# A change to a kernel

A Trainium2 kernel in raw Bass. Each change is traced through the code before it is run; then its result is given, and at the end why.

## The inputs

From the reference program:

~~~python
D_MODEL = 1024
BATCH = 1
SEQ = 1024
DEPTH = 1
DEC_BATCH = 1
DEC_SEQ = 32
PAST_LEN = 512
CHUNK = 64
NORM_EPS = 1e-6
ML_HEADS = 4
ML_HEAD_DIM = 128
ML_WIDTH = ML_HEADS * ML_HEAD_DIM
SWA_HEADS = 8
SWA_KV_HEADS = 2
SWA_GROUP = SWA_HEADS // SWA_KV_HEADS
SWA_HEAD_DIM = 64
SWA_WIDTH = SWA_HEADS * SWA_HEAD_DIM
SWA_KV_WIDTH = SWA_KV_HEADS * SWA_HEAD_DIM
WINDOW = 128
WINDOW_CHUNKS = WINDOW // CHUNK
ROPE_THETA = 500000.0
ROPE_DIM = SWA_HEAD_DIM // 4
MIX_WIDTH = ML_WIDTH + SWA_WIDTH
IN_SPLITS = (ML_WIDTH, 2 * ML_WIDTH, 3 * ML_WIDTH, 4 * ML_WIDTH, 4 * ML_WIDTH + ML_HEADS, 4 * ML_WIDTH + 2 * ML_HEADS, 4 * ML_WIDTH + 2 * ML_HEADS + SWA_WIDTH, 4 * ML_WIDTH + 2 * ML_HEADS + SWA_WIDTH + SWA_KV_WIDTH)
IN_COLS = 4 * ML_WIDTH + 2 * ML_HEADS + SWA_WIDTH + 2 * SWA_KV_WIDTH
PEER_HEADS = 8
N_KEYS = 128
N_EXPERTS = N_KEYS * N_KEYS
PEER_TOPK = 16
PEER_KEY_DIM = 256
PEER_HALF = PEER_KEY_DIM // 2
PEER_BLOCK = 128
~~~

The reference program's inputs, by name, type and shape:

~~~text
x_prompt: float32 [1, 1024, 1024]
x_sample: float32 [1, 32, 1024]
cache_swa_k: float32 [1, 1, 128, 2, 64]
cache_swa_v: float32 [1, 1, 128, 2, 64]
state_mlstm_c: float32 [1, 1, 4, 128, 128]
state_mlstm_n: float32 [1, 1, 4, 128]
state_mlstm_m: float32 [1, 1, 4]
norm_mix_w: float32 [1, 1024]
w_in: float32 [1, 1024, 2824]
mlstm_if_bias: float32 [1, 8]
mlstm_norm_w: float32 [1, 512]
swa_sinks: float32 [1, 8]
w_out: float32 [1, 1024, 1024]
norm_ffn_w: float32 [1, 1024]
peer_w_q: float32 [1, 1024, 2048]
peer_sub_keys_1: float32 [1, 128, 128]
peer_sub_keys_2: float32 [1, 128, 128]
peer_u: float32 [1, 16384, 1024]
peer_v: float32 [1, 16384, 1024]
norm_final_w: float32 [1024]
~~~

## The kernel

This version passes the check below. Parts that the changes do not touch are left out, as marked.

~~~python
from contextlib import ExitStack
import concourse.bass as bass
import numpy as np
from concourse import mybir
F32 = mybir.dt.float32
U32 = mybir.dt.uint32
I32 = mybir.dt.int32
ALU = mybir.AluOpType
ACT = mybir.ActivationFunctionType
AX = mybir.AxisListType
P = 128
D = 1024
DC = D // P
SEQ = 1024
DEC = 32
PAST = 512
MH, MD = 4, 128
MW = MH * MD
QH, KVH, HD = 8, 2, 64
GRP = QH // KVH
WIN = 128
CHUNK = 64
ROT = 8
THETA = 500000.0
COLS = 4 * MW + 2 * MH + QH * HD + 2 * KVH * HD
PH, NK, TOPK = 8, 128, 16
QC = 2 * PH
EPS = 1e-6
BIG = 1e30
LOW = -3.0e38
TILES = 1 + SEQ // P
SAMPLE = TILES - 1
OFF_Q, OFF_K, OFF_O = 0, MW, 2 * MW
OFF_G = 3 * MW
OFF_SQ = OFF_G + 2 * MH
OFF_SK = OFF_SQ + QH * HD
OFF_SV = OFF_SK + KVH * HD
PJ = OFF_SV + KVH * HD
PC = [(c, min(512, COLS - c)) for c in range(0, COLS, 512)]
NC_ = len(PC)
SUB = 32
NU = 5
NV = 7
GROUPS = 2 * (SEQ // SUB + 1)
FIRST = 4
AGAIN = 288
PE_AT = [("qk_transpose", 0, 5), ("gate_sums", 0, 11), ("spread_max", 0, 15), ("products", 0, 21), ("outer", 0, 25),
         ("attn_transpose", 0, 33), ("attn_scores", 0, 37), ("probs_transpose", 0, 46), ("attn_out", 0, 50), ("final_weights", 0, 51),
         ("cat_transpose", 0, 54)]
PE_AT += [("out_proj", i, 58 + i // 2) for i in range(8)] + [("h2_transpose", 0, 69)]
PE_AT += [("query", i, 73 + i) for i in range(16)] + [("score_keys", i, 90 + i) for i in range(4)]
ACT_AT = [("softplus", 0, 7), ("qk_copy", 0, 8), ("decay_matrix", 0, 17), ("decay_weights", 0, 19), ("state_part", 0, 23),
          ("squares", 0, 27), ("order_heads", 0, 31), ("attn_copy", 0, 35), ("softmax_exp", 0, 43), ("probs_copy", 0, 48),
          ("cat_copy", 0, 56), ("norm_root", 0, 65), ("h2_copy", 0, 71)]
ACT_AT += [("query_copy", i, 77 + 4 * i) for i in range(4)]
DVE_AT = [("gates", 0, 5), ("qk_copy", 0, 9), ("running_max", 0, 13), ("decay_args", 0, 17), ("decay_weights", 0, 19),
          ("mlstm_out", 0, 25), ("new_state", 0, 27), ("rotate", 0, 29), ("mlstm_cat", 0, 31), ("attn_copy", 0, 35),
          ("softmax_max", 0, 39), ("softmax_max", 1, 40), ("softmax_args", 0, 41), ("softmax_sum", 0, 46), ("probs_copy", 0, 48),
          ("concat", 0, 52), ("finish", 0, 53), ("cat_copy", 0, 56), ("residual", 0, 63), ("normalise", 0, 67), ("h2_copy", 0, 71)]
EARLY_END = 57
def rows_of(m):
    return DEC if m == SAMPLE else P
def window(m):
    return 8 * TOPK * (m - 1) - 50
def slot_of(m, r):
    if m == 1:
        return -TOPK + r * 94 // 100
    if m == 2:
        return 78 + r * 120 // 100
    if m == 3:
        return 206 + r * 85 // 100 if r < 51 else 262 + (r - 51) * 60 // 100
    if m == 4:
        return 396 + r * 60 // 100
    if m == SAMPLE:
        return window(m) + 16 + r * 106 // 100
    return window(m) + r * 124 // 100
def keep_at(m):
    return 8 * TOPK * m - 52
def project_at(m, c, half):
    return AGAIN + 2 * (((m - FIRST) * NC_ + c) * 2 + half)
def by_slot(table):
    out = {}
    for m in range(1, TILES):
        for s, i, r in table:
            out.setdefault(slot_of(m, r), []).append((s, i, m))
    return out
def by_chunk(table):
    out = {}
    for s, i, r in table:
        if r < EARLY_END:
            out.setdefault(NC_ + r * 16 // EARLY_END, []).append((s, i, 0))
    return out
def program(nc, x_prompt, x_sample, cache_k, cache_v, st_c, st_n, st_m, norm_mix_w, w_in, if_bias, mnorm_w, sinks,
# ... lines 94 to 99 left out
    proj_d = nc.dram_tensor("proj_scratch", (TILES * P, COLS), F32, kind="Internal").ap()
    def x_rows(m):
        return xs_d if m == SAMPLE else xp_d[m * P:(m + 1) * P, :]
    def row0(m):
        return 0 if m == SAMPLE else (m + 1) * P
    with ExitStack() as ctx:
        def sb(name, shape, dt=F32):
            return ctx.enter_context(nc.sbuf_tensor(name, shape, dt))
        def sem(name):
            return ctx.enter_context(nc.semaphore(name))
# ... lines 110 to 137 left out
        rot = sb("rot", [P, 2 * ROT])
# ... lines 139 to 148 left out
        nr1 = sb("nr1", [P, 2, 3])
# ... lines 150 to 188 left out
        po_again = weights[:, tail + D:tail + D + 512]
        stash = pj[:, 0:QC * NK]
        po = [(sc[:, :, :].rearrange("p c k -> p (c k)") if c < 4 else part)[:, c % 4 * 512:c % 4 * 512 + PC[c][1]] for c in range(NC_)]
        first = [pj[:, 0:512], pj[:, 512:1024], vx[:, :, 0:MD], pj[:, 1024:1536], pj[:, 1536:2048], pj[:, 2048:PJ]]
# ... lines 193 to 195 left out
        mx = ctx.enter_context(nc.psum_tensor("mx", [P, 4, 512], F32))
        h2p = ctx.enter_context(nc.psum_tensor("h2p", [P, D], F32))
        acc = ctx.enter_context(nc.psum_tensor("acc", [P, D], F32))
        pbank = [acc[:, c % 2 * 512:c % 2 * 512 + PC[c][1]] for c in range(NC_)]
        pbank_again = [mx[:, 2 + c % 2, 0:PC[c][1]] for c in range(NC_)]
# ... lines 201 to 205 left out
        win_in, x1_in, x1_again_in = [sem(f"win_in{c}") for c in range(NC_)], [sem("x1_in0"), sem("x1_in1")], sem("x1_again_in")
        rms1_ready, rinv1_ready, h1_transposed = sem("rms1_ready"), sem("rinv1_ready"), sem("h1_transposed")
        hT1_act, hT1_dve, chunk_ready = sem("hT1_act"), sem("hT1_dve"), sem("chunk_ready")
        chunk_act, chunk_dve = sem("chunk_act"), sem("chunk_dve")
        proj_out, po_out = [sem(f"proj_out{c}") for c in range(NC_)], sem("po_out")
# ... lines 211 to 213 left out
        p_in, x_in = sem("p_in"), sem("x_in")
# ... lines 215 to 226 left out
        query_ready, qT_ready, keys_scored, sc_ready = sem("query_ready"), sem("qT_ready"), sem("keys_scored"), sem("sc_ready")
# ... lines 228 to 236 left out
        outs_done, st_ready, st_copied, st_out = sem("outs_done"), sem("st_ready"), sem("st_copied"), sem("st_out")
        def copy_probs(eng, half, n):
            copy = eng.copy if half == 0 else eng.tensor_copy
            src = mx[:, 2 * half:2 * half + 2, :].rearrange("p b (h w t) -> p (b h) w t", h=2, w=2)
            dst = pT[:, 4 * half:4 * half + 4, :, :]
            copy(dst[:, :, 0, 0:n], src[:, :, 0, 0:n])
            copy(dst[0:n, :, 1, 0:n], src[0:n, :, 1, 0:n])
        block = ctx.enter_context(nc.Block())
        @block.sync
        def _(sp):
            def load_x1(m):
                if m >= 2:
                    sp.wait_ge(h1_transposed, m - 1)
                    sp.wait_ge(rms1_ready, m - 1)
                sp.dma_start(x1[m % 2][:, :], x_rows(m)).then_inc(x1_in[m % 2], 16)
            def load_x1_again(m):
                if m > FIRST:
                    sp.wait_ge(h1_transposed, m)
                    sp.wait_ge(rms1_ready, m)
                for q in range(P // rows_of(m)):
                    sp.dma_start(x1_again[q * rows_of(m):(q + 1) * rows_of(m), :], x_rows(m)).then_inc(x1_again_in, 16)
            def load_p(m):
                sp.wait_ge(keys_scored, m)
                if m == FIRST:
                    sp.wait_ge(sc_ready, m)
                if m == SAMPLE:
                    sp.wait_ge(outs_done, 16 * 4)
                r, n = row0(m), rows_of(m)
                sp.dma_start(pj[0:n, 0:OFF_O], proj_d[r:r + n, 0:2 * MW]).then_inc(p_in, 16)
                sp.dma_start(vx[0:n, :, 0:MD], proj_d[r:r + n, 2 * MW:3 * MW].rearrange("t (h e) -> t h e", h=MH)).then_inc(p_in, 16)
                sp.dma_start(pj[0:n, OFF_O:PJ], proj_d[r:r + n, 3 * MW:COLS]).then_inc(p_in, 16)
                sp.dma_start(rot[0:n, :], rot_tab[r:r + n, :]).then_inc(p_in, 16)
            def load_x(m):
                if m >= 2:
                    sp.wait_ge(y_out, 16 * (m - 1))
                sp.dma_start(xt[m % 2][0:rows_of(m), :], x_rows(m)).then_inc(x_in, 16)
            def store_y(m):
                sp.wait_ge(y_ready, m + 1)
                r, n = row0(m), rows_of(m)
                sp.dma_start(y[r:r + n, :], xt[m % 2][0:n, :]).then_inc(y_out, 16)
            def store_state(c, n_, m_, count):
                sp.wait_ge(st_copied, count)
                sp.dma_start(c[0, 0].rearrange("h e d -> e h d"), ch[count - 1][:, 0:MW].rearrange("e (h d) -> e h d", h=MH)).then_inc(st_out, 16)
                sp.dma_start(n_[0, 0], ch[count - 1][0:MH, 512:640]).then_inc(st_out, 16)
                sp.dma_start(m_[0, 0].rearrange("(h a) -> h a", a=1), mrow[:, :]).then_inc(st_out, 16)
            def store_proj(m, c):
                sp.wait_ge(chunk_dve if c % 2 else chunk_act, 3 * m + c // 2 + 1)
                c0, w = PC[c]
                r, n = row0(m), rows_of(m)
                sp.dma_start(proj_d[r:r + n, c0:c0 + w], po[c][0:n, :]).then_inc(proj_out[c], 16)
            def load_win(c):
                c0, w = PC[c]
                sp.dma_start(win_s[c], w_in[0, :, c0:c0 + w].rearrange("(k p) c -> p k c", p=P)).then_inc(win_in[c], 16)
            def load_wq(k):
                sp.dma_start(wq_s[:, k:k + 2, :], w_q[0, k * P:(k + 2) * P, :].rearrange("(k p) c -> p k c", p=P)).then_inc(wq_in, 16)
            def load_wout():
                sp.dma_start(wout_s, w_out[0].rearrange("(k p) c -> p k c", p=P)).then_inc(wout_in, 16)
            def project_again():
                load_x1_again(FIRST)
                sp.wait_ge(mixed_ready, FIRST)
                load_win(0)
                load_win(1)
                sp.wait_ge(query_ready, 4 * FIRST)
                for c in range(2, NC_):
                    load_win(c)
                for m in range(FIRST, SAMPLE):
                    load_x1_again(m + 1)
                    for c, (c0, w) in enumerate(PC):
                        sp.wait_ge(chunk_dve if c % 2 else chunk_act, 3 * m + c // 2 + 1)
                        sp.dma_start(proj_d[row0(m):row0(m) + P, c0:c0 + w], po_again[:, 0:w]).then_inc(po_out, 16)
                sp.wait_ge(chunk_ready, NC_ * SAMPLE + 1)
                load_wout()
                load_wq(0)
                load_wq(2)
                sp.wait_ge(chunk_act, 3 * SAMPLE + 1)
                for c, (c0, w) in enumerate(PC):
                    if c == 4:
                        sp.wait_ge(chunk_dve, 3 * SAMPLE + 1)
                        load_wq(4)
                    q = c % 4 * SUB
                    sp.dma_start(proj_d[0:DEC, c0:c0 + w], po_again[q:q + SUB, 0:w]).then_inc(po_out, 16)
                sp.wait_ge(po_out, 16 * NC_ * (TILES - FIRST))
                load_wq(6)
            sp.dma_start(nm8, norm_mix_w[0].rearrange("(k c) -> k c", c=P)).then_inc(nmw_in, 16)
            load_x1(0)
            for c in range(NC_):
# ... lines 323 to 331 left out
            sp.dma_start(ffw[SUB:SUB + DC, :], norm_final_w.rearrange("(k c) -> k c", c=P)).then_inc(const_in, 16)
            sp.dma_start(rot[:, :], rot_tab[row0(0):row0(0) + P, :]).then_inc(const_in, 16)
            for old, new in ((cache_k, ks), (cache_v, vs)):
                sp.dma_start(new[0, 0, 0:WIN - DEC], old[0, 0, DEC:WIN]).then_inc(outs_done, 16)
# ... lines 336 to 343 left out
            for c in range(NC_):
                sp.wait_ge(chunk_ready, NC_ * (FIRST - 1) + c + 1)
                if c == 1:
                    load_wout()
# ... lines 348 to 353 left out
            for m in range(2, TILES):
# ... lines 355 to 370 left out
                load_x(m)
            sp.wait_ge(rope_ready, TILES)
            sp.dma_start(ks[0, 0, WIN - DEC:WIN].rearrange("s g d -> s (g d)"), pj[0:DEC, OFF_SK:OFF_SV]).then_inc(outs_done, 16)
            sp.dma_start(vs[0, 0, WIN - DEC:WIN].rearrange("s g d -> s (g d)"), pj[0:DEC, OFF_SV:PJ]).then_inc(outs_done, 16)
# ... lines 375 to 378 left out
            sp.wait_ge(outs_done, 16 * 6)
            sp.wait_ge(y_out, 16 * TILES)
        @block.gpsimd
        def _(pool):
            for t, v in ((ident, 0.0), (triu, 1.0), (dmask, 0.0), (ones, 1.0), (wmask, 0.0), (ea, 0.0)):
                pool.memset(t[:], v)
            pool.iota(iota_i[:, :], [[1, TOPK]], base=0, channel_multiplier=0)
            pool.drain()
            pool.affine_select(out=ident[:, :], in_=ident[:, :], compare_op=ALU.not_equal, fill=1.0, base=0,
                               pattern=[[-1, P]], channel_multiplier=1)
            for t, fill in ((triu, 0.0), (dmask, BIG)):
                pool.affine_select(out=t[:, :], in_=t[:, :], compare_op=ALU.is_ge, fill=fill, base=0,
                                   pattern=[[1, P]], channel_multiplier=-1)
            pool.memset(wmask[:, 0:WIN], -BIG)
            pool.memset(wmask[0:CHUNK, WIN + CHUNK:], -BIG)
            pool.drain().then_inc(pool_const, 1)
            def gather_u(g, k):
                n = TOPK * g + k
                if k == 0:
                    pool.wait_ge(topk_done, g + 1)
                if n >= NU:
                    pool.wait_ge(u_free, n - NU + 1)
                pool.indirect_dma_start(ring[:, n % NU, :], None, u_d,
                                        bass.IndirectOffsetOnAxis(ap=idx[:, g % 4, k:k + 1], axis=0)).then_inc(u_in[n % NU], 16)
            def gather_v(g, k):
                n = TOPK * g + k
                if n >= NV:
                    pool.wait_ge(v_free, n - NV + 1)
                pool.indirect_dma_start(ring[:, NU + n % NV, :], None, v_d,
                                        bass.IndirectOffsetOnAxis(ap=idx[:, g % 4, k:k + 1], axis=0)).then_inc(v_in[n % NV], 16)
            for k in range(TOPK):
                gather_u(0, k)
            for g in range(GROUPS):
                for k in range(TOPK):
                    if g + 1 < GROUPS:
                        gather_u(g + 1, k)
                    gather_v(g, k)
        @block.scalar
        def _(act):
            S = nc.scalar
            def rms1(m):
                b = m % 2
                if m < FIRST:
                    act.wait_ge(x1_in[b], 16 * (m // 2 + 1))
                    x, junk1 = x1[b], hT1[b]
                else:
                    act.wait_ge(x1_again_in, 16 * (m - FIRST + (1 if m < SAMPLE else 4)))
                    act.wait_ge(query_ready, 4 * FIRST)
                    x, junk1 = x1_again, hT1_again[b]
                if m >= 2:
                    act.wait_ge(chunk_ready, NC_ * (m - 1))
                S.activation(junk1.rearrange("p k t -> p (k t)"), x, ACT.Square, accum_out=nr1[:, b, 0:1])
                act.drain()
                S.activation(nr1[:, b, 1:2], nr1[:, b, 0:1], ACT.Sqrt, scale=1.0 / D, bias=epsc[:, 0:1])
                act.drain().then_inc(rms1_ready, 1)
            def hT1_copy(m):
                n = rows_of(m)
                act.wait_ge(h1_transposed, m + 1)
                act.wait_ge(nmw_ready, 1)
                to, src = (hT1[m % 2], h2p[:, 0:512]) if m < FIRST else (hT1_again[m % 2], mx[:, 0, :])
                for k in range(4):
                    S.activation(to[:, k, 0:n], src[:, k * P:k * P + n], ACT.Copy, scale=nmw[:, k:k + 1])
                act.drain().then_inc(hT1_act, 1)
            def chunk_copy(m, c):
                act.wait_ge(chunk_ready, NC_ * m + c + 1)
                act.wait_ge(rinv1_ready, m + 1)
                scale = nr1[:, m % 2, 2:3]
                if m >= FIRST:
                    if m > FIRST or c > 0:
                        act.wait_ge(po_out, 16 * (NC_ * (m - FIRST) + c))
                    if m == SAMPLE:
                        S.activation(po_again[:, :], mx[:, 2, :], ACT.Copy, scale=scale)
                    else:
                        S.activation(po_again[:, 0:PC[c][1]], pbank_again[c], ACT.Copy, scale=scale)
                else:
                    if m >= 2:
                        act.wait_ge(proj_out[c], 16 * (m - 1))
                    if m == 0 and c == 2:
                        S.activation(first[c], pbank[c].rearrange("p (h e) -> p h e", h=MH), ACT.Copy, scale=scale)
                    else:
                        S.activation(first[c] if m == 0 else po[c], pbank[c], ACT.Copy, scale=scale)
                act.drain().then_inc(chunk_act, 1)
            early = by_chunk(ACT_AT)
            def proj_tile(m):
                if m < FIRST - 1:
                    rms1(m + 1)
                for c in range(NC_):
                    if c == 3 and m < FIRST - 1:
                        hT1_copy(m + 1)
                    if c % 2 == 0:
                        chunk_copy(m, c)
                    for s, i, _ in early.get(NC_ * m + c, ()):
                        mix(s, i, 0)
            def copy_state_out(count):
                act.wait_ge(st_ready, count)
                S.copy(ch[count - 1][:, 0:MW], mx[:, 0, :])
                S.copy(ch[count - 1][0:MH, 512:640], mx[0:MH, 1, 0:P])
                act.drain().then_inc(st_copied, 1)
# ... lines 477 to 545 left out
            def keep_scores(m):
                act.wait_ge(keys_scored, m + 1)
                if m == 0:
                    for c in range(4):
                        act.wait_ge(proj_out[c], 16 * (FIRST - 1))
                else:
                    act.wait_ge(topk_done, 8 * m)
                used = 4 if m == SAMPLE else QC
                src = stash if m == FIRST - 1 else mx[:, :, :].rearrange("p b c -> p (b c)")[:, 0:used * NK]
                S.copy(sc[:, 0:used, :].rearrange("p c k -> p (c k)"), src)
                act.drain().then_inc(sc_ready, 1)
            def stash_scores():
                act.wait_ge(keys_scored, FIRST)
                S.copy(stash, mx[:, :, :].rearrange("p b c -> p (b c)"))
                act.drain().then_inc(stashed, 1)
            def top_weights(g):
                act.wait_ge(topk_done, g + 1)
                if g > 0:
                    act.wait_ge(wk_ready, g)
                S.activation(ew[:, :], top[:, g % 3, :], ACT.Exp, bias=ntop[:, g % 3:g % 3 + 1], accum_out=ez[:, 0:1])
                act.drain().then_inc(exp_ready, 1)
            def gelu(g):
                act.wait_ge(dots_done, g + 1)
                S.activation(gl[:, :], dots[:, g % 2, :], ACT.Gelu)
                act.drain().then_inc(gelu_ready, 1)
# ... lines 571 to 598 left out
            for g in range(-1, GROUPS):
                for k in range(TOPK):
# ... lines 601 to 613 left out
                        stash_scores()
                        rms1(FIRST)
                        hT1_copy(FIRST)
                    for m in range(FIRST, TILES):
                        if m < SAMPLE and t == project_at(m, 1, 0):
                            rms1(m + 1)
                        if m < SAMPLE and t == project_at(m, 4, 0) + 1:
                            hT1_copy(m + 1)
                        for c in range(0, NC_ if m < SAMPLE else 1, 2):
                            if t == project_at(m, c, 1) + 1:
                                chunk_copy(m, c)
                    if t == window(SAMPLE) + 2:
                        copy_state_out(1)
                    if t == window(TILES) + 2:
# ... lines 628 to 630 left out
        def _(dve):
            V = nc.vector
            def bc(ap, *shape):
                return ap.broadcast_to(list(shape))
# ... lines 635 to 643 left out
            dve.drain().then_inc(const_ready, 1)
            def norm1(m):
                dve.wait_ge(rms1_ready, m + 1)
                V.reciprocal(nr1[:, m % 2, 2:3], nr1[:, m % 2, 1:2])
                dve.drain().then_inc(rinv1_ready, 1)
            def hT1_copy(m):
                n = rows_of(m)
                dve.wait_ge(h1_transposed, m + 1)
                to, src = (hT1[m % 2], h2p[:, 512:]) if m < FIRST else (hT1_again[m % 2], mx[:, 1, :])
                V.tensor_tensor(to[:, 4:8, 0:n], src.rearrange("p (k t) -> p k t", k=4)[:, :, 0:n], bc(nmw[:, 4:8].unsqueeze(2), P, 4, n), ALU.mult)
                dve.drain().then_inc(hT1_dve, 1)
            def chunk_copy(m, c):
                dve.wait_ge(chunk_ready, NC_ * m + c + 1)
                rinv = nr1[:, m % 2, 2:3]
                if m >= FIRST:
                    dve.wait_ge(po_out, 16 * (NC_ * (m - FIRST) + c))
                    V.tensor_scalar(po_again[:, 0:PC[c][1]], pbank_again[c], rinv, None, ALU.mult)
                else:
                    if m >= 2:
                        dve.wait_ge(proj_out[c], 16 * (m - 1))
                    V.tensor_scalar(first[c] if m == 0 else po[c], pbank[c], rinv, None, ALU.mult)
                dve.drain().then_inc(chunk_dve, 1)
            def chunk_copy_sample():
                dve.wait_ge(chunk_ready, NC_ * SAMPLE + 2)
                dve.wait_ge(po_out, 16 * (NC_ * (SAMPLE - FIRST) + 4))
                for c in (4, 5):
                    r, w = slice((c - 4) * SUB, (c - 3) * SUB), PC[c][1]
                    V.tensor_scalar(po_again[r, 0:w], mx[r, 3, 0:w], nr1[r, SAMPLE % 2, 2:3], None, ALU.mult)
                dve.drain().then_inc(chunk_dve, 1)
            def set_nmw():
                dve.wait_ge(nmw_transposed, 1)
                V.tensor_copy(nmw[:, :], mx[:, 2, 0:DC])
                dve.drain().then_inc(nmw_ready, 1)
            early = by_chunk(DVE_AT)
            def proj_tile(m):
                if m < FIRST - 1:
                    norm1(m + 1)
                for c in range(NC_):
                    if c == 3 and m < FIRST - 1:
                        hT1_copy(m + 1)
                    if c % 2:
                        chunk_copy(m, c)
                    for s, i, _ in early.get(NC_ * m + c, ()):
                        mix(s, i, 0)
            def set_keys():
                dve.wait_ge(keysT_ready, 1)
                V.tensor_copy(kT[:, :, :].rearrange("p a k -> p (a k)"), mx[:, 3, 0:2 * NK])
                V.tensor_copy(mnw[:, :], mx[:, 3, 2 * NK:2 * NK + MH])
                dve.drain().then_inc(keysT_copied, 1)
            def set_state():
                dve.wait_ge(stateT_ready, 1)
                V.tensor_copy(ct[:, :, 0:MD], mx[:, 0, :].rearrange("p (h e) -> p h e", h=MH))
                V.tensor_copy(ct[:, :, MD:MD + 1], mx[:, 1, 0:MH].rearrange("p (h a) -> p h a", a=1))
                V.tensor_copy(ktw[:, 0:P], mx[:, 2, 0:P])
                dve.drain().then_inc(state_set, 1)
            def mix(s, i, m):
                n = rows_of(m)
                if s == "gates":
                    if m == 0:
                        dve.wait_ge(chunk_act, 3)
                        dve.wait_ge(const_in, 16 * 5)
                    else:
                        dve.wait_ge(p_in, 64 * m)
                    V.tensor_tensor(g8[0:n, :], pj[0:n, OFF_G:OFF_SQ], bias8[0:n, :], ALU.add)
                    dve.drain()
                    V.scalar_tensor_tensor(gab[0:n, 0, :], g8[0:n, 4:8], -1.0, g8[0:n, 4:8], ALU.mult, ALU.max)
# ... lines 710 to 898 left out
            def weigh(g):
                dve.wait_ge(exp_ready, g + 1)
                dve.wait_ge(gelu_ready, g + 1)
                V.reciprocal(ez[:, 1:2], ez[:, 0:1])
                dve.drain()
                V.scalar_tensor_tensor(coef[:, g % 2, :], gl[:, :], ez[:, 1:2], ew[:, :], ALU.mult, ALU.mult)
                dve.drain()
                if g >= 2:
                    dve.wait_ge(v_free, TOPK * (g - 1))
                V.tensor_tensor(wk[:, g % 2, :, :], bc(rept[:, :].unsqueeze(1), P, TOPK, SUB), bc(coef[:, g % 2, :].unsqueeze(2), P, TOPK, SUB), ALU.mult)
                dve.drain().then_inc(wk_ready, 1)
            def finish(m):
                n = rows_of(m)
                dve.wait_ge(yrms_ready, m + 1)
                dve.wait_ge(fiw_set, min(m, SAMPLE - 1) + 1)
                V.reciprocal(yr[0:n, 2:3], yr[0:n, 1:2])
                dve.drain()
                V.scalar_tensor_tensor(xt[m % 2][0:n, :], xt[m % 2][0:n, :], yr[0:n, 2:3], mx[0:n, 2:4, :].rearrange("p b c -> p (b c)"), ALU.mult, ALU.mult)
                dve.drain().then_inc(y_ready, 1)
# ... lines 918 to 929 left out
            for g in range(-1, GROUPS - 1):
                for k in range(TOPK):
# ... lines 932 to 953 left out
                    if t == AGAIN - 1:
                        norm1(FIRST)
                        hT1_copy(FIRST)
                    for m in range(FIRST, TILES):
                        if m < SAMPLE and t == project_at(m, 1, 0):
                            norm1(m + 1)
                        if m < SAMPLE and t == project_at(m, 4, 0) + 1:
                            hT1_copy(m + 1)
                        for c in range(1, NC_, 2):
                            if m < SAMPLE and t == project_at(m, c, 1) + 1:
                                chunk_copy(m, c)
                    if t == project_at(SAMPLE, 1, 1) + 1:
                        chunk_copy_sample()
            weigh(GROUPS - 1)
            finish(SAMPLE)
        @block.tensor
        def _(pe):
            T = nc.tensor
            def transpose1(m):
                n, b = rows_of(m), m % 2
                if m < FIRST:
                    pe.wait_ge(x1_in[b], 16 * (m // 2 + 1))
                    x, to = x1[b], [h2p[:, 0:512], h2p[:, 512:]]
                else:
                    pe.wait_ge(x1_again_in, 16 * (m - FIRST + (1 if m < SAMPLE else 4)))
                    x, to = x1_again, [mx[:, 0, :], mx[:, 1, :]]
                    if m == FIRST:
                        pe.wait_ge(stashed, 1)
                if m > 0:
                    pe.wait_ge(hT1_act, m)
                    pe.wait_ge(hT1_dve, m)
                for k in range(DC):
                    last = T.transpose(to[k // 4][:, k % 4 * P:k % 4 * P + n], x[0:n, k * P:(k + 1) * P], ident[0:n, 0:n])
                last.then_inc(h1_transposed, 1)
            def project(m, c):
                b = m % 2
                if c == 0:
                    pe.wait_ge(hT1_act, m + 1)
                    pe.wait_ge(hT1_dve, m + 1)
                if m == 0:
                    pe.wait_ge(win_in[c], 16)
                if not (m == 0 and c < 2):
                    pe.wait_ge(chunk_dve if c % 2 else chunk_act, 3 * m + c // 2)
                for k in range(DC):
                    last = T.matmul(pbank[c], hT1[b][:, k, :], win_s[c][:, k, :], start=k == 0, stop=k == DC - 1)
                last.then_inc(chunk_ready, 1)
            def project_again(m, c, half):
                b = m % 2
                if half == 0:
                    if c == 0:
                        pe.wait_ge(hT1_act, m + 1)
                        pe.wait_ge(hT1_dve, m + 1)
                    if m == FIRST:
                        pe.wait_ge(win_in[c], 32)
                    if not (m == FIRST and c < 2):
                        pe.wait_ge(chunk_dve if c % 2 else chunk_act, 3 * m + c // 2)
                for k in range(4 * half, 4 * half + 4):
                    if m < SAMPLE:
                        last = T.matmul(pbank_again[c], hT1_again[b][:, k, :], win_s[c][:, k, :], start=k == 0, stop=k == DC - 1)
                    else:
                        for i in range(4 * c, min(4 * c + 4, NC_)):
                            q = i % 4 * SUB
                            last = T.matmul(mx[q:q + SUB, 2 + c, 0:PC[i][1]], hT1_again[b][:, k, 0:SUB], win_s[i][:, k, :], start=k == 0, stop=k == DC - 1)
                if half == 1:
                    last.then_inc(chunk_ready, 1)
            early = by_chunk(PE_AT)
            def proj_tile(m):
                for c in range(NC_):
                    if c == 3 and m < FIRST - 1:
                        transpose1(m + 1)
                    project(m, c)
                    for s, i, _ in early.get(NC_ * m + c, ()):
                        mix(s, i, 0)
            def transpose_nmw():
                pe.wait_ge(nmw_in, 16)
                T.transpose(mx[:, 2, 0:DC], nm8, ident[0:DC, 0:DC]).then_inc(nmw_transposed, 1)
            def transpose_keys():
                pe.wait_ge(keys_landed, 16 * 3)
                for a in range(2):
                    T.transpose(mx[:, 3, a * NK:(a + 1) * NK], keys_in[:, a * P:(a + 1) * P], ident[:, :])
                last = T.transpose(mx[:, 3, 2 * NK:2 * NK + MH], mn4, ident[0:MH, 0:MH])
                last.then_inc(keysT_ready, 1)
            def transpose_state():
                pe.wait_ge(state_in, 16 * 6)
                for h in range(MH):
                    T.transpose(mx[:, 0, h * P:(h + 1) * P], ch[0][:, h * P:(h + 1) * P], ident[:, :])
                T.transpose(mx[:, 1, 0:MH], ch[0][0:MH, 512:640], ident[0:MH, 0:MH])
                T.transpose(mx[:, 2, 0:P], ch[0][:, 640:768], ident[:, :]).then_inc(stateT_ready, 1)
            def store_state(count):
                pe.wait_ge(state_ready, SAMPLE + count - 1)
                pe.wait_ge(sc_ready, SAMPLE + count - 1)
                for h in range(MH):
                    T.transpose(mx[:, 0, h * P:(h + 1) * P], ct[:, h, 0:MD], ident[:, :])
                T.transpose(mx[0:MH, 1, 0:P], ct[:, :, MD:MD + 1].rearrange("p h a -> p (h a)"), ident[:, :]).then_inc(st_ready, 1)
            def mix(s, i, m):
                n = rows_of(m)
                if s == "qk_transpose":
                    if m == 0:
                        pe.wait_ge(chunk_act, 1)
                        pe.wait_ge(chunk_dve, 1)
                        pe.wait_ge(keysT_copied, 1)
                    else:
                        pe.wait_ge(p_in, 64 * m)
                        pe.wait_ge(sc_ready, m)
                    if m == SAMPLE:
                        pe.wait_ge(state_set, 1)
# ... lines 1060 to 1172 left out
            def final_weights():
                for k in range(DC):
                    last = T.matmul(mx[:, 2 + k // 4, k % 4 * P:(k % 4 + 1) * P], ident[SUB:SUB + DC, SUB + k:SUB + k + 1].broadcast_to([DC, P]),
                                    ffw[SUB:SUB + DC, :], start=True, stop=True)
                last.then_inc(fiw_set, 1)
            def spread_rows(q):
                m, s = q // 4, q % 4
                r = slice(s * SUB, (s + 1) * SUB)
                if q > 0:
                    pe.wait_ge(dots_done, 2 * q)
                pe.wait_ge(h2_ready, m + 1)
                for half in range(2):
                    cols = slice(half * 512, half * 512 + 512)
                    for j in range(4):
                        last = T.matmul(h2p[j * SUB:(j + 1) * SUB, cols], ident[r, r], ch[m % 2][r, cols], start=True, stop=True)
                last.then_inc(h2p_set, 1)
            def gather_parts(q):
                m, s = q // 4, q % 4
                r = slice(s * SUB, (s + 1) * SUB)
                other = slice((s + 2) % 4 * SUB, (s + 2) % 4 * SUB + SUB)
                pe.wait_ge(part_ready, q + 1)
                for half in range(2):
                    cols = slice(half * 512, half * 512 + 512)
                    last = T.matmul(acc[r, cols], ident[other, other], part[other, cols], start=False, stop=True)
                last.then_inc(sub_ready, 1)
            def begin_parts(q):
                m, s = q // 4, q % 4
                r = slice(s * SUB, (s + 1) * SUB)
                if q >= 2:
                    pe.wait_ge(sub_out, q - 1)
                for half in range(2):
                    cols = slice(half * 512, half * 512 + 512)
                    T.matmul(acc[r, cols], ident[r, r], xt[m % 2][r, cols], start=True, stop=False)
# ... lines 1206 to 1216 left out
            for g in range(-1, GROUPS):
                for k in range(TOPK):
# ... lines 1219 to 1240 left out
                        mix(s, i, m)
                    if t == AGAIN - 1:
                        transpose1(FIRST)
                    for m in range(FIRST, TILES):
                        for c in range(NC_ if m < SAMPLE else 2):
                            for half in range(2):
                                if t == project_at(m, c, half):
                                    if c == 4 and half == 0:
                                        transpose1(m + 1)
                                    project_again(m, c, half)
                    if t == window(SAMPLE) + 1:
                        store_state(1)
                    if t == window(SAMPLE) + 13:
# ... lines 1254 to 1256 left out
                    if t == 8 * TOPK * SAMPLE + 4:
                        pe.wait_ge(sc_ready, TILES)
                        final_weights()
            gather_parts(GROUPS // 2 - 1)
_INS = ["x_prompt", "x_sample", "cache_swa_k", "cache_swa_v", "state_mlstm_c", "state_mlstm_n", "state_mlstm_m",
        "norm_mix_w", "w_in", "mlstm_if_bias", "mlstm_norm_w", "swa_sinks", "w_out", "norm_ffn_w", "peer_w_q",
        "peer_sub_keys_1", "peer_sub_keys_2", "peer_u", "peer_v", "norm_final_w"]
_OUTS = [(TILES * P, D), (1, 1, WIN, KVH, HD), (1, 1, WIN, KVH, HD), (1, 1, MH, MD, MD), (1, 1, MH, MD), (1, 1, MH),
         (1, 1, WIN, KVH, HD), (1, 1, WIN, KVH, HD), (1, 1, MH, MD, MD), (1, 1, MH, MD), (1, 1, MH)]
def rotation_table():
    pos = np.zeros(TILES * P, np.float32)
    pos[:DEC] = PAST + np.arange(DEC)
    pos[P:] = np.arange(SEQ)
    inv = np.float32(THETA) ** (-np.arange(ROT, dtype=np.float32) * np.float32(2.0) / np.float32(2 * ROT))
    ang = (pos[:, None] * inv[None, :].astype(np.float32)).astype(np.float32)
    return np.concatenate([np.cos(ang), np.sin(ang)], axis=1).astype(np.float32)
def kernel(**inputs):
# ... lines 1274 to 1277 left out
    for name in _INS + ["rotation"]:
        a = rotation_table() if name == "rotation" else np.ascontiguousarray(inputs[name])
        arrays[f"in_{name}_dram"] = a
        args.append(nc.dram_tensor(f"in_{name}_dram", a.shape, mybir.dt.from_np(a.dtype), kind="ExternalInput").ap())
    for i, shape in enumerate(_OUTS):
        args.append(nc.dram_tensor(f"out_{i}_dram", shape, F32, kind="ExternalOutput").ap())
# ... lines 1284 to 1289 left out
~~~

## The check

Each version is built for the chip and then run in the instruction-level simulator with its race detector on. The run must end, and the outputs must be finite and agree with the reference within bounds. A version can fail by a data race, a semaphore race, a deadlock, NaN or inf, wrong values, a read of memory that it has not written, or a refusal by the build. The simulator fills memory that was never written with NaN and refuses most reads of bytes that still belong to an earlier tile.

## Change 1, to the kernel above

~~~diff
--- before.py
+++ after.py
@@ -44,19 +44,21 @@
 GROUPS = 2 * (SEQ // SUB + 1)
 FIRST = 4
 AGAIN = 288
+ORDER = [0, 1, 2, 3, 5, 6, 7, SAMPLE, FIRST]
+AT_S, AT_LAST = TILES - 2, TILES - 1
 PE_AT = [("qk_transpose", 0, 5), ("gate_sums", 0, 11), ("spread_max", 0, 15), ("products", 0, 21), ("outer", 0, 25),
          ("attn_transpose", 0, 33), ("attn_scores", 0, 37), ("probs_transpose", 0, 46), ("attn_out", 0, 50), ("final_weights", 0, 51),
          ("cat_transpose", 0, 54)]
-PE_AT += [("out_proj", i, 58 + i // 2) for i in range(8)] + [("h2_transpose", 0, 69)]
-PE_AT += [("query", i, 73 + i) for i in range(16)] + [("score_keys", i, 90 + i) for i in range(4)]
+PE_AT += [("out_proj", i, 58 + i // 2) for i in range(8)] + [("h2_transpose", 0, 72)]
+PE_AT += [("query", i, 75 + i) for i in range(16)] + [("score_keys", i, 91 + i) for i in range(4)]
 ACT_AT = [("softplus", 0, 7), ("qk_copy", 0, 8), ("decay_matrix", 0, 17), ("decay_weights", 0, 19), ("state_part", 0, 23),
           ("squares", 0, 27), ("order_heads", 0, 31), ("attn_copy", 0, 35), ("softmax_exp", 0, 43), ("probs_copy", 0, 48),
-          ("cat_copy", 0, 56), ("norm_root", 0, 65), ("h2_copy", 0, 71)]
-ACT_AT += [("query_copy", i, 77 + 4 * i) for i in range(4)]
+          ("cat_copy", 0, 56), ("norm_root", 0, 68), ("h2_copy", 0, 74)]
+ACT_AT += [("query_copy", i, 79 + 4 * i) for i in range(4)]
 DVE_AT = [("gates", 0, 5), ("qk_copy", 0, 9), ("running_max", 0, 13), ("decay_args", 0, 17), ("decay_weights", 0, 19),
           ("mlstm_out", 0, 25), ("new_state", 0, 27), ("rotate", 0, 29), ("mlstm_cat", 0, 31), ("attn_copy", 0, 35),
           ("softmax_max", 0, 39), ("softmax_max", 1, 40), ("softmax_args", 0, 41), ("softmax_sum", 0, 46), ("probs_copy", 0, 48),
-          ("concat", 0, 52), ("finish", 0, 53), ("cat_copy", 0, 56), ("residual", 0, 63), ("normalise", 0, 67), ("h2_copy", 0, 71)]
+          ("concat", 0, 52), ("finish", 0, 53), ("cat_copy", 0, 56), ("residual", 0, 66), ("normalise", 0, 70), ("h2_copy", 0, 74)]
 EARLY_END = 57
 def rows_of(m):
     return DEC if m == SAMPLE else P
@@ -70,14 +72,20 @@
     if m == 3:
         return 206 + r * 85 // 100 if r < 51 else 262 + (r - 51) * 60 // 100
     if m == 4:
-        return 396 + r * 60 // 100
+        return 390 + r * 60 // 100
     if m == SAMPLE:
         return window(m) + 16 + r * 106 // 100
     return window(m) + r * 124 // 100
 def keep_at(m):
     return 8 * TOPK * m - 52
-def project_at(m, c, half):
-    return AGAIN + 2 * (((m - FIRST) * NC_ + c) * 2 + half)
+def project_at(n, c, half):
+    return AGAIN + 2 * (((n - FIRST) * NC_ + c) * 2 + half) - (2 * 2 * (NC_ - 2) if n == AT_LAST else 0)
+def chunks_until(n):
+    return NC_ * n if n <= AT_S else NC_ * (n - 1) + 2
+def copies_until(n):
+    return 3 * n if n <= AT_S else 3 * (n - 1) + 1
+def p_landed(m):
+    return 64 * m if m < FIRST else 64 * (m - 1) + 16
 def by_slot(table):
     out = {}
     for m in range(1, TILES):
@@ -249,19 +257,21 @@
                     sp.wait_ge(h1_transposed, m - 1)
                     sp.wait_ge(rms1_ready, m - 1)
                 sp.dma_start(x1[m % 2][:, :], x_rows(m)).then_inc(x1_in[m % 2], 16)
-            def load_x1_again(m):
-                if m > FIRST:
-                    sp.wait_ge(h1_transposed, m)
-                    sp.wait_ge(rms1_ready, m)
+            def load_x1_again(n):
+                m = ORDER[n]
+                if n > FIRST:
+                    sp.wait_ge(h1_transposed, n)
+                    sp.wait_ge(rms1_ready, n)
                 for q in range(P // rows_of(m)):
                     sp.dma_start(x1_again[q * rows_of(m):(q + 1) * rows_of(m), :], x_rows(m)).then_inc(x1_again_in, 16)
             def load_p(m):
                 sp.wait_ge(keys_scored, m)
-                if m == FIRST:
-                    sp.wait_ge(sc_ready, m)
                 if m == SAMPLE:
                     sp.wait_ge(outs_done, 16 * 4)
                 r, n = row0(m), rows_of(m)
+                if m == FIRST:
+                    sp.dma_start(rot[0:n, :], rot_tab[r:r + n, :]).then_inc(p_in, 16)
+                    return
                 sp.dma_start(pj[0:n, 0:OFF_O], proj_d[r:r + n, 0:2 * MW]).then_inc(p_in, 16)
                 sp.dma_start(vx[0:n, :, 0:MD], proj_d[r:r + n, 2 * MW:3 * MW].rearrange("t (h e) -> t h e", h=MH)).then_inc(p_in, 16)
                 sp.dma_start(pj[0:n, OFF_O:PJ], proj_d[r:r + n, 3 * MW:COLS]).then_inc(p_in, 16)
@@ -299,24 +309,26 @@
                 sp.wait_ge(query_ready, 4 * FIRST)
                 for c in range(2, NC_):
                     load_win(c)
-                for m in range(FIRST, SAMPLE):
-                    load_x1_again(m + 1)
+                for n in range(FIRST, AT_S):
+                    load_x1_again(n + 1)
                     for c, (c0, w) in enumerate(PC):
-                        sp.wait_ge(chunk_dve if c % 2 else chunk_act, 3 * m + c // 2 + 1)
-                        sp.dma_start(proj_d[row0(m):row0(m) + P, c0:c0 + w], po_again[:, 0:w]).then_inc(po_out, 16)
-                sp.wait_ge(chunk_ready, NC_ * SAMPLE + 1)
-                load_wout()
-                load_wq(0)
-                load_wq(2)
-                sp.wait_ge(chunk_act, 3 * SAMPLE + 1)
+                        sp.wait_ge(chunk_dve if c % 2 else chunk_act, copies_until(n) + c // 2 + 1)
+                        sp.dma_start(proj_d[row0(ORDER[n]):row0(ORDER[n]) + P, c0:c0 + w], po_again[:, 0:w]).then_inc(po_out, 16)
+                load_x1_again(AT_LAST)
+                sp.wait_ge(chunk_act, copies_until(AT_S) + 1)
                 for c, (c0, w) in enumerate(PC):
                     if c == 4:
-                        sp.wait_ge(chunk_dve, 3 * SAMPLE + 1)
-                        load_wq(4)
+                        sp.wait_ge(chunk_dve, copies_until(AT_S) + 1)
                     q = c % 4 * SUB
                     sp.dma_start(proj_d[0:DEC, c0:c0 + w], po_again[q:q + SUB, 0:w]).then_inc(po_out, 16)
-                sp.wait_ge(po_out, 16 * NC_ * (TILES - FIRST))
-                load_wq(6)
+                for c in range(1, NC_):
+                    sp.wait_ge(chunk_ready, chunks_until(AT_LAST) + c + 1)
+                    if c == 1:
+                        load_wout()
+                    else:
+                        if c == NC_ - 1:
+                            sp.wait_ge(po_out, 16 * NC_ * (TILES - 1 - FIRST))
+                        load_wq(2 * (c - 2))
             sp.dma_start(nm8, norm_mix_w[0].rearrange("(k c) -> k c", c=P)).then_inc(nmw_in, 16)
             load_x1(0)
             for c in range(NC_):
@@ -422,17 +434,17 @@
                     act.wait_ge(x1_in[b], 16 * (m // 2 + 1))
                     x, junk1 = x1[b], hT1[b]
                 else:
-                    act.wait_ge(x1_again_in, 16 * (m - FIRST + (1 if m < SAMPLE else 4)))
+                    act.wait_ge(x1_again_in, 16 * (m - FIRST + (1 if m < AT_S else 4)))
                     act.wait_ge(query_ready, 4 * FIRST)
                     x, junk1 = x1_again, hT1_again[b]
                 if m >= 2:
-                    act.wait_ge(chunk_ready, NC_ * (m - 1))
+                    act.wait_ge(chunk_ready, chunks_until(m - 1))
                 S.activation(junk1.rearrange("p k t -> p (k t)"), x, ACT.Square, accum_out=nr1[:, b, 0:1])
                 act.drain()
                 S.activation(nr1[:, b, 1:2], nr1[:, b, 0:1], ACT.Sqrt, scale=1.0 / D, bias=epsc[:, 0:1])
                 act.drain().then_inc(rms1_ready, 1)
             def hT1_copy(m):
-                n = rows_of(m)
+                n = rows_of(ORDER[m])
                 act.wait_ge(h1_transposed, m + 1)
                 act.wait_ge(nmw_ready, 1)
                 to, src = (hT1[m % 2], h2p[:, 0:512]) if m < FIRST else (hT1_again[m % 2], mx[:, 0, :])
@@ -440,13 +452,18 @@
                     S.activation(to[:, k, 0:n], src[:, k * P:k * P + n], ACT.Copy, scale=nmw[:, k:k + 1])
                 act.drain().then_inc(hT1_act, 1)
             def chunk_copy(m, c):
-                act.wait_ge(chunk_ready, NC_ * m + c + 1)
+                act.wait_ge(chunk_ready, chunks_until(m) + c + 1)
                 act.wait_ge(rinv1_ready, m + 1)
                 scale = nr1[:, m % 2, 2:3]
-                if m >= FIRST:
+                if m == AT_LAST:
+                    if c == 2:
+                        S.activation(first[c], pbank_again[c].rearrange("p (h e) -> p h e", h=MH), ACT.Copy, scale=scale)
+                    else:
+                        S.activation(first[c], pbank_again[c], ACT.Copy, scale=scale)
+                elif m >= FIRST:
                     if m > FIRST or c > 0:
                         act.wait_ge(po_out, 16 * (NC_ * (m - FIRST) + c))
-                    if m == SAMPLE:
+                    if m == AT_S:
                         S.activation(po_again[:, :], mx[:, 2, :], ACT.Copy, scale=scale)
                     else:
                         S.activation(po_again[:, 0:PC[c][1]], pbank_again[c], ACT.Copy, scale=scale)
@@ -614,14 +631,14 @@
                         stash_scores()
                         rms1(FIRST)
                         hT1_copy(FIRST)
-                    for m in range(FIRST, TILES):
-                        if m < SAMPLE and t == project_at(m, 1, 0):
-                            rms1(m + 1)
-                        if m < SAMPLE and t == project_at(m, 4, 0) + 1:
-                            hT1_copy(m + 1)
-                        for c in range(0, NC_ if m < SAMPLE else 1, 2):
-                            if t == project_at(m, c, 1) + 1:
-                                chunk_copy(m, c)
+                    for n in range(FIRST, TILES):
+                        if n < AT_LAST and t == project_at(n, 1, 0):
+                            rms1(n + 1)
+                        if n < AT_LAST and t == project_at(n, 4 if n < AT_S else 1, 0) + 1:
+                            hT1_copy(n + 1)
+                        for c in range(0, NC_ if n != AT_S else 1, 2):
+                            if t == project_at(n, c, 1) + 1:
+                                chunk_copy(n, c)
                     if t == window(SAMPLE) + 2:
                         copy_state_out(1)
                     if t == window(TILES) + 2:
@@ -647,15 +664,17 @@
                 V.reciprocal(nr1[:, m % 2, 2:3], nr1[:, m % 2, 1:2])
                 dve.drain().then_inc(rinv1_ready, 1)
             def hT1_copy(m):
-                n = rows_of(m)
+                n = rows_of(ORDER[m])
                 dve.wait_ge(h1_transposed, m + 1)
                 to, src = (hT1[m % 2], h2p[:, 512:]) if m < FIRST else (hT1_again[m % 2], mx[:, 1, :])
                 V.tensor_tensor(to[:, 4:8, 0:n], src.rearrange("p (k t) -> p k t", k=4)[:, :, 0:n], bc(nmw[:, 4:8].unsqueeze(2), P, 4, n), ALU.mult)
                 dve.drain().then_inc(hT1_dve, 1)
             def chunk_copy(m, c):
-                dve.wait_ge(chunk_ready, NC_ * m + c + 1)
+                dve.wait_ge(chunk_ready, chunks_until(m) + c + 1)
                 rinv = nr1[:, m % 2, 2:3]
-                if m >= FIRST:
+                if m == AT_LAST:
+                    V.tensor_scalar(first[c], pbank_again[c], rinv, None, ALU.mult)
+                elif m >= FIRST:
                     dve.wait_ge(po_out, 16 * (NC_ * (m - FIRST) + c))
                     V.tensor_scalar(po_again[:, 0:PC[c][1]], pbank_again[c], rinv, None, ALU.mult)
                 else:
@@ -664,11 +683,11 @@
                     V.tensor_scalar(first[c] if m == 0 else po[c], pbank[c], rinv, None, ALU.mult)
                 dve.drain().then_inc(chunk_dve, 1)
             def chunk_copy_sample():
-                dve.wait_ge(chunk_ready, NC_ * SAMPLE + 2)
-                dve.wait_ge(po_out, 16 * (NC_ * (SAMPLE - FIRST) + 4))
+                dve.wait_ge(chunk_ready, chunks_until(AT_S) + 2)
+                dve.wait_ge(po_out, 16 * (NC_ * (AT_S - FIRST) + 4))
                 for c in (4, 5):
                     r, w = slice((c - 4) * SUB, (c - 3) * SUB), PC[c][1]
-                    V.tensor_scalar(po_again[r, 0:w], mx[r, 3, 0:w], nr1[r, SAMPLE % 2, 2:3], None, ALU.mult)
+                    V.tensor_scalar(po_again[r, 0:w], mx[r, 3, 0:w], nr1[r, AT_S % 2, 2:3], None, ALU.mult)
                 dve.drain().then_inc(chunk_dve, 1)
             def set_nmw():
                 dve.wait_ge(nmw_transposed, 1)
@@ -703,7 +722,9 @@
                         dve.wait_ge(chunk_act, 3)
                         dve.wait_ge(const_in, 16 * 5)
                     else:
-                        dve.wait_ge(p_in, 64 * m)
+                        dve.wait_ge(p_in, p_landed(m))
+                        if m == FIRST:
+                            dve.wait_ge(chunk_act, copies_until(TILES))
                     V.tensor_tensor(g8[0:n, :], pj[0:n, OFF_G:OFF_SQ], bias8[0:n, :], ALU.add)
                     dve.drain()
                     V.scalar_tensor_tensor(gab[0:n, 0, :], g8[0:n, 4:8], -1.0, g8[0:n, 4:8], ALU.mult, ALU.max)
@@ -954,15 +975,15 @@
                     if t == AGAIN - 1:
                         norm1(FIRST)
                         hT1_copy(FIRST)
-                    for m in range(FIRST, TILES):
-                        if m < SAMPLE and t == project_at(m, 1, 0):
-                            norm1(m + 1)
-                        if m < SAMPLE and t == project_at(m, 4, 0) + 1:
-                            hT1_copy(m + 1)
+                    for n in range(FIRST, TILES):
+                        if n < AT_LAST and t == project_at(n, 1, 0):
+                            norm1(n + 1)
+                        if n < AT_LAST and t == project_at(n, 4 if n < AT_S else 1, 0) + 1:
+                            hT1_copy(n + 1)
                         for c in range(1, NC_, 2):
-                            if m < SAMPLE and t == project_at(m, c, 1) + 1:
-                                chunk_copy(m, c)
-                    if t == project_at(SAMPLE, 1, 1) + 1:
+                            if n != AT_S and t == project_at(n, c, 1) + 1:
+                                chunk_copy(n, c)
+                    if t == project_at(AT_S, 1, 1) + 1:
                         chunk_copy_sample()
             weigh(GROUPS - 1)
             finish(SAMPLE)
@@ -970,12 +991,12 @@
         def _(pe):
             T = nc.tensor
             def transpose1(m):
-                n, b = rows_of(m), m % 2
+                n, b = rows_of(ORDER[m]), m % 2
                 if m < FIRST:
                     pe.wait_ge(x1_in[b], 16 * (m // 2 + 1))
                     x, to = x1[b], [h2p[:, 0:512], h2p[:, 512:]]
                 else:
-                    pe.wait_ge(x1_again_in, 16 * (m - FIRST + (1 if m < SAMPLE else 4)))
+                    pe.wait_ge(x1_again_in, 16 * (m - FIRST + (1 if m < AT_S else 4)))
                     x, to = x1_again, [mx[:, 0, :], mx[:, 1, :]]
                     if m == FIRST:
                         pe.wait_ge(stashed, 1)
@@ -1006,9 +1027,9 @@
                     if m == FIRST:
                         pe.wait_ge(win_in[c], 32)
                     if not (m == FIRST and c < 2):
-                        pe.wait_ge(chunk_dve if c % 2 else chunk_act, 3 * m + c // 2)
+                        pe.wait_ge(chunk_dve if c % 2 else chunk_act, copies_until(m) + c // 2)
                 for k in range(4 * half, 4 * half + 4):
-                    if m < SAMPLE:
+                    if m != AT_S:
                         last = T.matmul(pbank_again[c], hT1_again[b][:, k, :], win_s[c][:, k, :], start=k == 0, stop=k == DC - 1)
                     else:
                         for i in range(4 * c, min(4 * c + 4, NC_)):
@@ -1052,8 +1073,12 @@
                         pe.wait_ge(chunk_act, 1)
                         pe.wait_ge(chunk_dve, 1)
                         pe.wait_ge(keysT_copied, 1)
+                    elif m == FIRST:
+                        pe.wait_ge(chunk_act, copies_until(TILES))
+                        pe.wait_ge(chunk_dve, copies_until(TILES))
+                        pe.wait_ge(sc_ready, m)
                     else:
-                        pe.wait_ge(p_in, 64 * m)
+                        pe.wait_ge(p_in, p_landed(m))
                         pe.wait_ge(sc_ready, m)
                     if m == SAMPLE:
                         pe.wait_ge(state_set, 1)
@@ -1241,13 +1266,13 @@
                         mix(s, i, m)
                     if t == AGAIN - 1:
                         transpose1(FIRST)
-                    for m in range(FIRST, TILES):
-                        for c in range(NC_ if m < SAMPLE else 2):
+                    for n in range(FIRST, TILES):
+                        for c in range(NC_ if n != AT_S else 2):
                             for half in range(2):
-                                if t == project_at(m, c, half):
-                                    if c == 4 and half == 0:
-                                        transpose1(m + 1)
-                                    project_again(m, c, half)
+                                if t == project_at(n, c, half):
+                                    if n < AT_LAST and c == (4 if n < AT_S else 1) and half == 0:
+                                        transpose1(n + 1)
+                                    project_again(n, c, half)
                     if t == window(SAMPLE) + 1:
                         store_state(1)
                     if t == window(SAMPLE) + 13:
~~~

### Trace

1. Hunks, in diff order.
- Tables: `ORDER`, `AT_S=7`, `AT_LAST=8`; later residual, norm, h2, query and score offsets.
- `slot_of(4)` starts at 390. `project_at` moves the last position back 16. New `chunks_until`, `copies_until`, `p_landed`.
- SP: `load_x1_again` by position; `load_p(4)` loads only `rot`, with its `sc_ready` wait removed; the stores and weight reloads of `project_again` change.
- ACT and DVE: `rms1`, `hT1_copy`, `chunk_copy`, `chunk_copy_sample` and their schedule; position 8 copies into `first[c]` (`pj`, `vx`).
- DVE `gates` and PE `qk_transpose` waits; PE `transpose1`, `project_again` and schedule (`mx` banks 0-3).

2. Constants. COLS = 2048+8+512+256 = 2824, so `NC_`=6 and the last width is 264. Positions 4,5,6,7,8 hold tiles 5,6,7,sample,4. `chunks_until` gives 42 at 7 and 44 at 8, and the last chunk reaches 50. `copies_until` gives 21, 22, and 25 at 9. ACT makes 21 copies, then 1, then 3 (c=0,2,4), giving 25. DVE makes 21, then the sample's one, then c=1,3,5, giving 25. The counts agree.

3. `x1_again_in`. Loads number 1,1,1 for positions 4-6, four for the sample, and one for 8. The waits are 16·(1,2,3,7,8) by `m - FIRST + (1 if m < AT_S else 4)`. Could a later load's increments fill an earlier count? Load 8 waits `h1_transposed` 8 and `rms1_ready` 8, both reached only after load 7 was consumed. Counts are exact.

4. Slots. Position 7 runs at 360, 362, 364, 366. Position 8 starts at 384-16=368 and its last half is at 390. PE at 364 does `transpose1(8)` into `mx` banks 0,1 after `hT1_act` and `hT1_dve` 8; the sample matmuls use banks 2,3. ACT: `chunk_copy(7,0)` 363, `rms1(8)` 364, `hT1_copy(8)` 365, copies at 371, 379, 387. DVE: `norm1(8)` 364, `hT1_copy(8)` 365, sample copy 367, copies at 375, 383, 391. Each waits only on work placed earlier, so no cycle is formed here.

5. Does SP reach `load_x1_again(8)` in time? It follows position 6's stores, needing counts 21 from copies at slots up to 359. PE needs the load at 364. `chunk_copy(6,5)` on DVE needs `po_out` 16·17, supplied by stores SP issues earlier. Closed.

6. `hT1_again[0]` and `nr1[:,0]`. `rms1(8)` writes junk after `chunk_ready` 42, which is all matmuls of position 6, the previous user. `norm1(8)` waits `rms1_ready` 9; ACT's last use of the old scale, `chunk_copy(6,4)`, precedes that on ACT. The sample uses parity 1 in both its matmuls and `nr1[r, AT_S % 2, 2:3]`. Position 8's ACT copies wait `rinv1_ready` 9. DVE writes the upper half after `rms1_ready` 9, so the junk write comes first.

7. Banks at position 8. PE c=0 waits `chunk_act` 22, c=1 waits `chunk_dve` 22, c=2 and 3 wait 23, c=4 and 5 wait 24. Each is the copy that empties that bank, as the PSUM collision rule requires. The sample's column groups fill all four quadrants of bank 2, and DVE reads rows 0-63 of bank 3; those rows are written.

8. `po_again`. The ACT sample copy waits `po_out` 288, all 18 earlier stores. SP stores c=0..3. DVE waits 16·22=352, exactly the DMAs issued by then, and writes rows 0-63. SP stores c=4,5 after `chunk_dve` 22. A full count means all landed, by the Trainium skill's page on DMA.

9. Suspicion: position 8 writes `pj` while the stashed scores of tile 3 are unread, now that the `sc_ready` wait is gone. `keep_scores(3)` is placed by `keep_at(3)`=332. ACT issues it before `chunk_copy(7,0)` at 363 and drains it. PE's c=0 at position 8 waits `chunk_act` 22, so `chunk_ready` 45 and above follow that read, and DVE's write of `pj[:,512:1024]` waits 46. ACT's own writes follow its drain. The exact emission line of `keep_scores` is left out; `keep_at` is what is printed.

10. Other readers of `pj` and `vx`: tile 3's last stage is r=94, slot 262+25=287, before any position 8 copy. Keeping the scores waited `topk_done` 24, so DVE's tile 3 work is behind it, and PE order covers the matmuls. The vx copy splits 512 into 4×128; `first[5]` is 2312-2048=264 wide, matching `PC[5]`. PSUM to SBUF fp32 copies are legal on both engines.

11. Weight reloads. `wout` takes 8·1024=8192 words, two `win` chunks; each `load_wq` takes 4096, one chunk. The exact placement is left out, but the sizes match the old gating. `wout` waits 46 (c=1 done), then wq 0,2,4,6 wait 47 to 50. The last also waits `po_out` 16·6·4=384, which is 18+6 stores. If it covers `x1_again`, the `chunk_ready` 50 behind `hT1_act` 9 puts both its readers earlier. The reload count is unchanged.

12. `p_in`. Tiles 1-3 give 192, tile 4 adds 16: 208 = `p_landed(4)`. Tile 5: 272. Sample: 464 = 7·64+16. `gates` for tile 4 waits 208 for `rot` and `chunk_act` 25 for `pj`; DVE's own copies were drained at 391. PE waits both 25s and `sc_ready` 4. Overwriting `rot` waits `keys_scored` 4, past tile 3's rotate. Readers of `p_in` inside the partly left out `mix` cannot be checked.

13. Does `load_p(5)` read stored projections? `project_again` ends only after `po_out` 384, so tiles 5-7 and the sample have landed. Tile 4 rows of `proj_d` are never written, and `load_p(4)` returns before reading them.

14. Tables. Query at 75-90, `query_copy` at 79,83,87,91, scores at 91-94: producers keep their order. Last slots are 72, 190, 287, 446, 578, against `keep_at` 76, 204, stash after 287, 460, 588; the sample's is 961 against 972. Tile 4's first stage, r=5, is slot 393, after copies at 387 and 391. SP is held until slot 390, and no printed stage between 366 and 390 needs another load from it.

15. Weighing. No count, bank or order fails in the printed lines. The riskiest new access is DVE and ACT writing `pj` over the stash, closed by `pe.wait_ge(... copies_until(m) + c // 2)` behind ACT's scores copy. Remaining doubt rests on left-out waits in `mix` and the memory map. The forecast is a pass.

Verdict before the run: it passes the check (chance of passing: 84 in 100).

### Result

The version passed the check. It also gave the right result on a Trainium2 chip.

## Why change 1 passed

A near version failed with a data race:

~~~text
PsumBankConflict: PSUM bank conflict (core 0): PE WRITE(mx) and the earlier Activation READ(mx) both use PSUM bank 2, partitions 0-31, and nothing orders them: the earlier instruction is Activation instruction #320 and engine PE is only synchronized with Activation instructions through #316.
Prior Instruction I-9649 : ACT Activation wait:S[rinv1_ready]>=9 out=[dt.float32@pj_set+1536:[[2312, 128], [1, 512]]] in=[dt.float32@mx_set+1024:[[2048, 128], [1, 512]], 0, dt.float32@nr1_set+2:[[6, 128], [1, 1]], 0] func=ActivationFunctionType.Copy 
[cut]
~~~

From that version to this one:

~~~diff
--- before.py
+++ after.py
@@ -73,5 +73,5 @@
         return 206 + r * 85 // 100 if r < 51 else 262 + (r - 51) * 60 // 100
     if m == 4:
-        return 390 + r * 64 // 100
+        return 390 + r * 60 // 100
     if m == SAMPLE:
         return window(m) + 16 + r * 106 // 100
@@ -82,7 +82,7 @@
     return AGAIN + 2 * (((n - FIRST) * NC_ + c) * 2 + half) - (2 * 2 * (NC_ - 2) if n == AT_LAST else 0)
 def chunks_until(n):
-    return NC_ * n if n <= AT_S else NC_ * AT_S + 2
+    return NC_ * n if n <= AT_S else NC_ * (n - 1) + 2
 def copies_until(n):
-    return 3 * n if n <= AT_S else 3 * AT_S + 1
+    return 3 * n if n <= AT_S else 3 * (n - 1) + 1
 def p_landed(m):
     return 64 * m if m < FIRST else 64 * (m - 1) + 16
~~~

The riskiest place is where tile 4's mixing takes over `mx` from position 8's copies. Those copies read banks 2 and 3 through `pbank_again`. By the code, ACT reaches `chunk_act` 21 + 1 + 3 = 25, and DVE reaches the same total on `chunk_dve`. Before `qk_transpose`, PE waits `pe.wait_ge(chunk_act, copies_until(TILES))` and the matching `chunk_dve` wait. With `3 * (n - 1) + 1`, `copies_until(9)` is 25, so every copy has drained.

The near version had `3 * AT_S + 1`. It also gives 22 at n = 8, but stays 22 at n = 9. The waits then asked only for the sample's copy. PE's strongest `chunk_act` wait remained the one before c = 4, `copies_until(8) + 2` = 24, which covers the copy of c = 2. The named ACT instruction writes `pj_set+1536`, which is `first[4]`, so it is copy c = 4, which reads bank 2. The PE write is likely tile 4's first transposes; the message does not print that instruction.

The rule is the message's: two engines on one bank and partitions need an order. The Trainium skill's PSUM page calls such overlap a hardware error. The near version on a chip: not run.

The trace in hindsight. The forecast was right. Step 2 decided it by counting `copies_until` "25 at 9" against ACT's 21 + 1 + 3 and DVE's 21 + 1 + 3. Step 12 applied it: "PE waits both 25s". Step 7's 22, 23, 24 explain why copy c = 4 was uncovered in the near version. Step 15 ranked the `pj` stash as riskiest, while the near run broke at the bank handover.

Steps 9, 11, 12 and 13 rested partly on left-out lines: where `keep_scores` is issued, the weight map, the other waits in `mix`, and where `load_p` is called. The pass shows that they hold together in the simulator, and the chip run separately gave right results.

To carry over. When a prefix count such as `copies_until` gains an irregular position, evaluate it at the end value its callers pass, here `TILES`, as well as at each position, and compare it with the increments made before the PSUM banks are reused.
